# A change to a kernel

A Trainium2 kernel in raw Bass. Each change is traced through the code before it is run; then its result is given, and at the end why.

## The inputs

From the reference program:

~~~python
D_MODEL = 1024
BATCH = 1
SEQ = 128
DEPTH = 2
DEC_BATCH = 1
DEC_SEQ = 512
PAST_LEN = 128
GRID_W = 64
N_MIXERS = 2
N_ATTN_LAYERS = (DEPTH + 1) // 2
N_SSM_LAYERS = DEPTH // 2
N_HEADS = 16
N_KV_HEADS = 4
HEAD_DIM = 64
Q_WIDTH = N_HEADS * HEAD_DIM
KV_WIDTH = N_KV_HEADS * HEAD_DIM
WINDOW = 128
BLOCK = 128
ROPE_BASE = 10000.0
SSM_WIDTH = D_MODEL
SSM_GROUP = 16
N_GROUPS = SSM_WIDTH // SSM_GROUP
STATE = 64
SSM_CHUNK = 128
D_FF = -(-8 * D_MODEL // (3 * 256)) * 256
DN_ALPHA = (2 * DEPTH) ** 0.25
DN_BETA = (8 * DEPTH) ** -0.25
LN_EPS = 1e-5
NEG_INF = -1e30
kernel_name = "hybrid_swa_s5_diffusion_step"
~~~

The reference program's inputs, by name, type and shape:

~~~text
x_prompt: float32 [1, 128, 1024]
x_sample: float32 [1, 512, 1024]
cache_k: float32 [1, 1, 128, 4, 64]
cache_v: float32 [1, 1, 128, 4, 64]
state_ssm_re: float32 [1, 1, 2, 64, 64]
state_ssm_im: float32 [1, 1, 2, 64, 64]
c: float32 [1, 1024]
c_ctx: float32 [1024]
w_ada: float32 [2, 1024, 6144]
b_ada: float32 [2, 6144]
ln_g: float32 [2, 2, 1024]
ln_b: float32 [2, 2, 1024]
w_qkv: float32 [1, 1024, 1536]
w_o: float32 [1, 1024, 1024]
attn_sink: float32 [1, 16]
ssm_w_in: float32 [1, 1024, 1024]
ssm_lam_re: float32 [1, 2, 64, 64]
ssm_lam_im: float32 [1, 2, 64, 64]
ssm_log_dt: float32 [1, 2, 64]
ssm_b_re: float32 [1, 2, 64, 64, 16]
ssm_b_im: float32 [1, 2, 64, 64, 16]
ssm_c_re: float32 [1, 2, 64, 16, 64]
ssm_c_im: float32 [1, 2, 64, 16, 64]
ssm_d: float32 [1, 1024]
ssm_w_glu: float32 [1, 1024, 2048]
ssm_w_out: float32 [1, 1024, 1024]
ffn_w1: float32 [2, 1024, 2816]
ffn_w3: float32 [2, 1024, 2816]
ffn_w2: float32 [2, 2816, 1024]
~~~

## The kernel

This version passes the check below. Parts that the changes do not touch are left out, as marked.

~~~python
from contextlib import ExitStack, nullcontext
import numpy as np
import concourse.bass as bass
from concourse import mybir
ACT = mybir.ActivationFunctionType
ALU = mybir.AluOpType
F32 = mybir.dt.float32
F32R = mybir.dt.float32r
P = 128
D = 1024
KT = D // P
CTX = 128
LAT = 512
TOK = CTX + LAT
# ... lines 15 to 18 left out
HD = 64
# ... lines 20 to 22 left out
CHUNK = 8
NCHUNK = TOK // CHUNK
CCH = CTX // CHUNK
LCH = LAT // CHUNK
ALPHA = 4.0 ** 0.25
LN_EPS = 1e-5
SCALE = HD ** -0.5
NEG = -1e30
# ... lines 31 to 36 stand in the diff
for _ph, (_f0, _n) in enumerate(PHASES):
    STAGES += [(f"up0{_ph}", 2 * _n), (f"down0{_ph}", 8)]
STAGES += [("win", 8), ("glu", 16), ("wout", 8)]
for _ph, (_f0, _n) in enumerate(PHASES):
# ... lines 41 to 43 left out
for _name, _n in STAGES:
    BASE[_name], COUNT[_name] = _at, _n
    _at += _n
PANELS = _at
# ... lines 48 to 54 stand in the diff
PAIRS_BEFORE, _at = {}, 0
for _name, _n in STAGES:
    PAIRS_BEFORE[_name] = _at
    if _name.startswith("up") or _name == "glu":
# ... lines 59 to 90 left out
        self.eng, self.sem, self.n, self.i, self.per = eng, sem, 0, None, 0
# ... lines 92 to 102 left out
def hybrid_step(nc, I, O):
    ctx = ExitStack()
    with ctx:
        def psum(name, shape):
            return ctx.enter_context(nc.psum_tensor(name, shape, F32))
        def sem(name):
            return ctx.enter_context(nc.semaphore(name))
        top = [((nc.sbuf_base + 63) // 64) * 64]
        def place(name, shape, dt=F32, at=None):
            size = int(np.prod(shape[1:])) * 4
            size = (size + 31) // 32 * 32
            where = top[0] if at is None else at
            t = nc.alloc_sbuf_tensor_at(name, shape, dt, offset=where)
            if at is None:
                top[0] += size
            return t, where + size
# ... lines 119 to 121 left out
        RAW = sb("RAW", [P, SLOTS, KT, P])
        WH = sb("WH", [P, SLOTS, KT, P], F32R)
        WL = sb("WL", [P, SLOTS, KT, P], F32R)
        IDENT = sb("IDENT", [P, P])
# ... lines 126 to 129 left out
        MODS = sb("MODS", [P, 2, MODQ, 2])
        SC = sb("SC", [P, KT, QUAD])
# ... lines 132 to 138 left out
        XH = sb("XH", [P, KT, TOK], F32R)
        xl_at = top[0]
        XL = sb("XL", [P, KT, TOK], F32R)
# ... lines 142 to 149 left out
        PIVOT, e = place("PIVOT", [P, TOK], at=e)
        SQA, _e = place("SQA", [P, 3, TOK], at=common_end + 12 * 4 * TOK)
        SQB, _e = place("SQB", [P, 3, TOK], at=xl_at + 4 * 4 * TOK)
        YT, e = place("YT", [P, 2, TOK], at=common_end + 2 * 4 * TOK)
        XM, e = place("XM", [P, 2, TOK], at=e)
        RSTD, e = place("RSTD", [P, TOK], at=e)
        RT, e = place("RT", [P, TOK], at=e)
        STD, ln_end = place("STD", [P, TOK], at=e)
# ... lines 158 to 160 left out
        assert ada_end <= ln_end
        ADA2, e = place("ADA2", [P, SLOTS, 2, 4 * P], at=e)
        ADA3, e = place("ADA3", [P, SLOTS, 2, 4 * P], at=e)
        assert e <= nc.sbuf_usable_end, (e, nc.sbuf_usable_end)
# ... lines 165 to 175 stand in the diff
        ROPE, e = place("ROPE", [P, 2, LAT], at=e)
        SWAP, e = place("SWAP", [P, LAT], at=e)
# ... lines 178 to 184 stand in the diff
        KM, e = place("KM", [P, GCH], at=e)
        BB, e = place("BB", [P, 2, GROUPS, GCH], at=ffn_end)
        CT, e = place("CT", [P, 2, KT, P], at=e)
# ... lines 188 to 193 left out
        assert e <= nc.sbuf_usable_end, (e, nc.sbuf_usable_end)
# ... lines 195 to 215 left out
        ADAX, _e = place("ADAX", [P, SLOTS, 2, 4 * P], at=xh_at)
        BTX, _e = place("BTX", [P, 3, 8, 2, P], at=xh_at)
# ... lines 218 to 220 left out
        UT, _e = place("UT", [P, SLOTS, TOK], at=e)
        CPL, e = place("CPL", [P, 2, 2, 2, 4, P], at=st_end)
        TOEP, e = place("TOEP", [P, 2, 8, P], at=e)
        YC, _e = place("YC", [NCHUNK, CHUNK, P], at=e)
# ... lines 225 to 235 left out
        M_SCR = nc.dram_tensor("m_scratch", (2, 2, SLOTS, MODQ * P), F32, kind="Internal").ap()
        K_SCR = nc.dram_tensor("k_scratch", (GROUPS, 2 * GCH, 15 * GCH), F32, kind="Internal").ap()
        U_SCR = nc.dram_tensor("u_scratch", (D, TOK), F32, kind="Internal").ap()
# ... lines 239 to 241 left out
        assert e <= nc.sbuf_usable_end, (e, nc.sbuf_usable_end)
        PS = psum("PS", [P, 8, 512])
        PSF = PS[:, :, :].rearrange("p b n -> p (b n)")
        def halves(bank):
            return PS[:, bank:bank + 2, 0:HALF]
        def by_half(ap):
# ... lines 248 to 253 stand in the diff
        pe_done = sem("pe_done")
        psum_free = sem("psum_free")
        silu_done = sem("silu_done")
# ... lines 257 to 277 left out
        ada_done = sem("ada_done")
# ... lines 279 to 285 left out
        ln_m, ln_off, ln_var = sem("ln_m"), sem("ln_off"), sem("ln_var")
        ln_sq, ln_sqsum, ln_ms, ln_std = sem("ln_sq"), sem("ln_sqsum"), sem("ln_ms"), sem("ln_std")
        ln_y, ln_x = sem("ln_y"), sem("ln_x")
# ... lines 289 to 294 stand in the diff
        ATTN_DMAS = 5
        (lam_in, ssm_in, ssm_a, ssm_v, ssm_t, bb_ready, g_ready, kern_ps, ks_copied, ks_ready, bp_ready, bt_ps, bt_ready,
         inc_ps, inc_a, inc_v, scan_t, scan_done, ent_a, ent_v, own_ps, own_out, y_ps, y_ready, yt_ps, fin_ps,
# ... lines 298 to 310 left out
        def panel_parts(name, i, u):
# ... lines 312 to 322 left out
            if name.startswith("up"):
                layer, ph = int(name[2]), int(name[3])
                w = I["ffn_w1" if u % 2 == 0 else "ffn_w3"][layer].rearrange("(k p) n -> p k n", p=P)
                return [(full, w[:, :, bass.ds(PHASES[ph][0] * P + 256 * i + P * (u // 2), P)])]
            if name.startswith("down"):
                layer, ph = int(name[4]), int(name[5])
# ... lines 329 to 337 left out
        def load_turn(sp, name, i, first=False, after_ada=0):
            for u in range(SLOTS):
                n = BASE[name] + SLOTS * i + u
                if after_ada:
                    sp.wait_ge(ada_done, after_ada - SLOTS + 1 + u)
                elif not first:
                    sp.wait_ge(hi_ready, n - SLOTS + 1)
                    sp.wait_ge(lo_ready, n - SLOTS + 1)
                parts = panel_parts(name, i, u)
                for dst, src in parts:
                    sp.dma_start(dst, src).then_inc(raw_in[u], 64 // len(parts))
# ... lines 349 to 351 left out
        def load_first_ada(sp):
            w = I["w_ada"][0].rearrange("(u k p) n -> u p k n", p=P, u=SLOTS)
            for group in range(GROUPS_IN[0]):
# ... lines 355 to 380 stand in the diff
                nc.scalar.wait_ge(pe_done, n - SLOTS + 1)
            nc.scalar.activation(WH[:, u], RAW[:, u], ACT.Copy).then_inc(hi_ready, 1)
        def split_lo(n, u):
            nc.vector.wait_ge(hi_ready, n + 1)
            nc.vector.tensor_tensor(WL[:, u], RAW[:, u], WH[:, u].bitcast(F32), ALU.subtract).then_inc(lo_ready, 1)
        def stage_loop(eng, name, body):
            trips = COUNT[name] // SLOTS
            if name in UNROLLED:
                for i in range(trips):
                    body(i, False)
            elif BASE[name] + COUNT[name] == PANELS:
                with loop(eng, trips - 1) as i:
                    body(i, False)
                body(trips - 1, True)
# ... lines 395 to 399 left out
        def pe_stage(pe, name, moving_h, moving_l, kt=KT, ready=None, count=0, paced=False):
# ... lines 401 to 410 left out
            def split_panel(n):
# ... lines 412 to 418 left out
                pe.wait_ge(hi_ready, n + 1)
                pe.wait_ge(lo_ready, n + 1)
            if paced:
                for u in range(SLOTS):
                    split_panel(base + u)
                for k in range(held):
                    pe.wait_ge(ready, count + k + 1)
                    for u in range(SLOTS):
                        tile(u, k)
            else:
                for u in range(2):
                    split_panel(base + u)
                    for k in range(held):
                        if u == 0:
                            pe.wait_ge(ready, count + k + 1)
# ... lines 434 to 438 left out
            for u in range(SLOTS):
# ... lines 440 to 442 left out
                for k in range(0 if whole else held, kt):
                    if u == 0:
                        pe.wait_ge(ready, count + k + 1)
                    ins = tile(u, k)
                ins.then_inc(pe_done, 1)
            def turn(i):
                for u in range(SLOTS):
                    if normed and u == 2:
                        pe.wait_ge(ln_pivot, norm_after.index(base + 8) + 1)
# ... lines 452 to 465 left out
            if name in UNROLLED:
                for i in range(COUNT[name] // SLOTS - 1):
                    turn(i)
            else:
                with loop(pe, COUNT[name] // SLOTS - 1) as i:
# ... lines 471 to 491 stand in the diff
        ADA_PARTS = [(0, 0, 2, 3, 0), (0, 2, 6, 7, 0), (1, 0, 2, 7, P), (1, 2, 6, 0, 0)]
        GROUPS_IN = [4, 12, 16, 24]
        def act_rows(group, bank):
            a = nc.scalar
            a.wait_ge(ada_done, SLOTS * group + SLOTS)
            if group > GROUPS_IN[0]:
                a.wait_ge(rows_out, 32 * (group - GROUPS_IN[0]))
            elif group:
                a.wait_ge(rows_t, group)
            a.activation(ROWS[:, :], PS[:, bank, :], ACT.Copy).then_inc(rows_read, 1)
        def pool_ada(part):
            g = nc.gpsimd
            layer, first, end, bank, c0 = ADA_PARTS[part]
            for group in range(GROUPS_IN[part - 1], GROUPS_IN[part]):
                g.wait_ge(rows_read, group + 1)
                at = SLOTS * P * group - MODQ * P * layer
                for s in range(2):
                    g.dma_start(M_SCR[layer, s][:, at:at + SLOTS * P], ROWS[s:P:QUAD, :]).then_inc(rows_out, 16)
            g.wait_ge(rows_out, 32 * (GROUPS_IN[part] - GROUPS_IN[0]))
# ... lines 511 to 513 left out
            for s in range(2):
                for u in range(SLOTS):
                    row = (2 * u + s) * n
                    g.dma_start(MT[row % P:row % P + n, part % 2, row // P], M_SCR[layer, s, u].rearrange("(q p) -> q p", p=P)
                                [first * KT:end * KT, :]).then_inc(mt_in, 16)
        def pe_first_mods(pe):
            def columns(group):
                pe.wait_ge(rows_read, group + 1)
# ... lines 522 to 531 left out
        def pe_mods(pe, part):
            layer, first, end, bank, c0 = ADA_PARTS[part]
            n = 2 * (end - first) * KT
            pe.wait_ge(mt_in, 16 * 2 * SLOTS * part)
            pe.wait_ge(rows_read, GROUPS_IN[max(part, 2)])
# ... lines 537 to 552 left out
        def pe_norm(pe, q):
            if q == 0:
                pe.wait_ge(ssm_a, 7)
            bank = 0 if q < 3 else 6
# ... lines 557 to 576 left out
        v_link = vchain.link
        def act_gated(name, func):
            base = BASE[name]
            def body(i, last):
                for c in range(2):
                    n = base + SLOTS * i + 2 * c
                    nc.scalar.wait_ge(pe_done, n + 1)
                    nc.scalar.activation(by_half(GT[:, c, :]), halves(4 * c), func).then_inc(silu_done, 1)
                    if not last:
                        split_hi(n + SLOTS, 2 * c, ada=ada_before(name))
                        split_hi(n + SLOTS + 1, 2 * c + 1, ada=ada_before(name))
                    nc.scalar.wait_ge(psum_free, n + 2)
                    nc.scalar.activation(HH[:, bass.ds(2 * i + c, 1), :].rearrange("p a t -> p (a t)"),
                                         HT[:, c, :], ACT.Copy).then_inc(hid_hi, 1)
                    if name in UNROLLED:
                        act_after_pair(name, 2 * i + c)
            stage_loop(nc.scalar, name, body)
        def dve_gated(name, pairs_before):
            base = BASE[name]
            def body(i, last):
                for c in range(2):
                    n = base + SLOTS * i + 2 * c
                    pair = pairs_before + 2 * i + c
                    nc.vector.wait_ge(silu_done, pair + 1)
                    nc.vector.wait_ge(pe_done, n + 2)
                    if pairs_before:
                        nc.vector.wait_ge(hid_lo, pair - 1)
                    nc.vector.tensor_tensor(by_half(HT[:, c, :]), halves(4 * c + 2), by_half(GT[:, c, :]),
                                            ALU.mult).then_inc(psum_free, 2)
                    if not last:
                        split_lo(n + SLOTS, 2 * c)
                        split_lo(n + SLOTS + 1, 2 * c + 1)
                    nc.vector.wait_ge(hid_hi, pair + 1)
                    one = bass.ds(2 * i + c, 1)
                    nc.vector.tensor_tensor(HL[:, one, :].rearrange("p a t -> p (a t)"), HT[:, c, :],
                                            HH[:, one, :].rearrange("p a t -> p (a t)").bitcast(F32),
                                            ALU.subtract).then_inc(hid_lo, 1)
                    if name in UNROLLED:
                        dve_after_pair(name, 2 * i + c)
            stage_loop(nc.vector, name, body)
        def act_split_only(name):
            base = BASE[name]
            def body(i, last):
                for u in range(SLOTS):
                    if not last:
                        split_hi(base + SLOTS * i + u + SLOTS, u, ada=ada_before(name))
                if name in ("down00", "down01") and i == 0:
                    store_kernels(SUMS_AFTER[name, 0])
# ... lines 625 to 666 left out
        def dve_residual(name, layer, gate):
            base = BASE[name]
            v = nc.vector
            def body(i, last):
                for u in range(SLOTS):
                    n = base + SLOTS * i + u
                    nc.vector.wait_ge(pe_done, n + 1)
                    tile = X[:, bass.ds(SLOTS * i + u, 1), :].rearrange("p a t -> p (a t)")
                    col = MODS[:, layer, bass.ds(gate * KT + SLOTS * i + u, 1), :].rearrange("p a s -> p (a s)")
                    for s, b, cols, where in stream_parts(layer == 1):
                        if layer == 0:
                            src, dst = PS[:, 2 * u + b, cols], tile[:, where]
                        else:
                            src = PS[:, 2 * u + b, 0:HALF].rearrange("p (t c) -> p t c", c=NCHUNK)[:, :, cols]
                            dst = tile[:, HALF * b:HALF * b + HALF].rearrange("p (t c) -> p t c", c=NCHUNK)[:, :, cols]
                        ins = nc.vector.scalar_tensor_tensor(out=dst, in0=src, scalar=col[:, s:s + 1], in1=dst,
                                                             op0=ALU.mult, op1=ALU.add)
                    ins.then_inc(psum_free, 1)
                    if not last:
                        split_lo(n + SLOTS, u)
                if name in ("down00", "down01") and i == 0:
                    dve_sums(SUMS_AFTER[name, 0])
                    dve_kernels(KERNELS_AFTER[name, 0])
            stage_loop(nc.vector, name, body)
        def dve_residual_norm(name, layer, gate, q):
# ... lines 692 to 694 left out
            def residual(k):
                v.wait_ge(pe_done, base + k + 1)
                col = MODS[:, layer, gate * KT + k, :]
# ... lines 698 to 759 left out
        def dve_store(name, dest):
            base = BASE[name]
            def body(i, last):
                for u in range(SLOTS):
                    n = base + SLOTS * i + u
                    nc.vector.wait_ge(pe_done, n + 1)
                    nc.vector.tensor_copy(by_half(dest[:, bass.ds(SLOTS * i + u, 1), :].rearrange("p a t -> p (a t)")),
                                          halves(2 * u)).then_inc(psum_free, 1)
                    if not last:
                        split_lo(n + SLOTS, u)
# ... lines 770 to 779 left out
        def dve_mods(part):
            v = nc.vector
            layer, first, end, bank, c0 = ADA_PARTS[part]
# ... lines 783 to 787 left out
            else:
                v.wait_ge(rows_t, GROUPS_IN[0])
# ... lines 790 to 807 left out
        def dve_norm(q):
            v = nc.vector
            bank = 0 if q < 3 else 6
            s = lambda i: NS[:, i, :]
            v.wait_ge(ln_mean, 2 * q + 2)
            v.tensor_copy(s(0), PS[:, bank, 0:5]).then_inc(ln_s, 1)
# ... lines 814 to 832 left out
        def dve_norm_scale(q, k):
# ... lines 834 to 841 left out
            v.scalar_tensor_tensor(out=YT[:, k % 2, :], in0=X[:, k, :], scalar=PV1[:, 2 * MODQ + KT * q + k:2 * MODQ + KT * q + k + 1],
                                   in1=RSTD[:, :] if k else PSF[:, 2048:2048 + TOK], op0=ALU.mult, op1=ALU.mult).then_inc(ln_y, 1)
        def act_norm(q):
# ... lines 845 to 850 left out
            a.activation(ACC[:, :], PSF[:, 1024:1024 + TOK], ACT.Copy).then_inc(ln_m, 1)
# ... lines 852 to 870 left out
        def dve_normed(q, r, layer, shift):
            v = nc.vector
            def low(k):
                v.wait_ge(xm_ready, KT * r + k + 1)
                v.wait_ge(xh_ready, KT * r + k + 1)
                v.tensor_tensor(XL[:, k, :], XM[:, k % 2, :], XH[:, k, :].bitcast(F32), ALU.subtract).then_inc(xl_ready, 1)
# ... lines 877 to 899 left out
        def act_normed(q, r, layer, shift):
            a = nc.scalar
            for k in range(KT):
# ... lines 903 to 908 left out
                if k == 0:
                    a.activation(RSTD[:, :], PSF[:, 2048:2048 + TOK], ACT.Copy).then_inc(ln_m, 1)
# ... lines 911 to 913 left out
        def dve_modulate(r, layer, shift, before):
            v = nc.vector
            def low(k):
                v.wait_ge(xh_ready, KT * r + k + 1)
                v.tensor_tensor(XL[:, k, :], XM[:, k % 2, :], XH[:, k, :].bitcast(F32), ALU.subtract).then_inc(xl_ready, 1)
# ... lines 919 to 932 left out
        def act_high(r, k):
            a = nc.scalar
            a.wait_ge(xm_ready, KT * r + k + 1)
            a.activation(XH[:, k, :], XM[:, k % 2, :], ACT.Copy).then_inc(xh_ready, 1)
        def dve_norm_modulate(q, r, layer, shift):
            dve_norm(q)
            dve_normed(q, r, layer, shift)
        def act_norm_modulate(q, r, layer, shift):
            act_norm(q)
            act_normed(q, r, layer, shift)
# ... lines 943 to 949 stand in the diff
        def first_key(block):
            return max(block - 1, 0)
        def pe_attention_start(pe):
            pe.wait_ge(psum_free, qkv_end)
            pe.wait_ge(attn_in, 16 * ATTN_DMAS)
            t = lambda bank, col, src: nc.tensor.transpose(PS[:, bank, P * col:P * col + P], src, IDENT[:, :])
            for bank in range(2):
                for b in range(2):
                    for d in range(2):
                        c0 = CTX + P * (2 * bank + b)
                        ins = t(bank, 2 * b + d, QKVT[:, 10 + d, c0:c0 + P])
                ins.then_inc(att_t, 1)
            for d in range(2):
                t(2, d, QKVT[:, 10 + d, 0:CTX])
# ... lines 964 to 968 left out
        def act_attention_start():
            a = nc.scalar
            for bank in range(2):
                a.wait_ge(att_t, bank + 1)
                a.activation(VN[:, 1 + 2 * bank:3 + 2 * bank, :].rearrange("p b d -> p (b d)"), PS[:, bank, :],
                             ACT.Copy).then_inc(att_kv, 1)
            a.wait_ge(att_t, 3)
            a.activation(VN[:, 0, :], PS[:, 2, 0:2 * P], ACT.Copy).then_inc(att_kv, 1)
            a.activation(KN[:, :], PS[:, 2, 2 * P:4 * P], ACT.Copy).then_inc(att_kv, 1)
            a.wait_ge(att_t, 4)
            a.activation(KCT[:, :, :].rearrange("p b d -> p (b d)"), PS[:, 3, 0:2 * P], ACT.Copy).then_inc(att_kv, 1)
        SWAP_HALVES = [(p + 16) % 32 for p in range(32)]
        def dve_rotate(out, src, cos, sin, swap):
            v = nc.vector
            v_link(v.stream_shuffle(swap, src, SWAP_HALVES))
            v_link(v.tensor_tensor(swap, swap, sin, ALU.mult))
            v_link(v.tensor_tensor(out, src, cos, ALU.mult))
            return v.tensor_tensor(out, out, swap, ALU.add)
        def dve_attention_start():
            v = nc.vector
            v.wait_ge(psum_free, qkv_end)
            v.wait_ge(attn_in, 16 * ATTN_DMAS)
# ... lines 991 to 1005 stand in the diff
            first = 4 * P if block == 0 else 0
            return MASK[:, first:first + P * key_tiles(block)]
        def dve_queries(t):
# ... lines 1009 to 1025 stand in the diff
                                       scale=1.0, scalar=-3.0e38, op0=ALU.add, op1=ALU.max,
                                       accum_out=STAT[:, 0, c + j:c + j + 1]).then_inc(att_max, 1)
            v.wait_ge(att_max, 4 * t + 4)
            row = lambda r: by_head(STAT[:, r, c:c + 4])
            sink = SINK[:, 8 * B:8 * B + 8].rearrange("p (h j) -> p j h", h=2)[:, 2 * pair:2 * pair + 2, :]
            v_link(v.scalar_tensor_tensor(out=row(1), in0=row(0), scalar=SCALE, in1=sink, op0=ALU.mult, op1=ALU.max))
            v_link(v.tensor_scalar(row(2), row(1), -1.0, None, ALU.mult))
# ... lines 1033 to 1039 stand in the diff
            for j in range(4):
                v.tensor_scalar(S[:, c + j, 0:width], S[:, c + j, 0:width], STAT[:, 7, c + j:c + j + 1], None,
                                ALU.mult).then_inc(att_p, 1)
# ... lines 1043 to 1066 stand in the diff
                a.activation(S[:, c + j, 0:width], S[:, c + j, 0:width], ACT.Exp, bias=STAT[:, 2, c + j:c + j + 1],
# ... lines 1068 to 1095 stand in the diff
                        pe.wait_ge(att_max, 4 * (t - 1) + 2 * j + h + 1)
                    rows = slice(HD * h, HD * h + HD)
                    keys = QKVT[rows, 8 + B, 0:CTX] if block is None else KCT[rows, B, :]
                    ins = nc.tensor.matmul(PS[:, 2 * j + h, 0:P], queries(block, B)[rows, 2 * pair + j, :], keys,
                                           start=True, stop=True)
                    if block is None:
                        ins.then_inc(att_s, 1)
                for h in range(2 if block is not None else 0):
                    rows = slice(HD * h, HD * h + HD)
                    first = P * first_key(block)
                    nc.tensor.matmul(PS[:, 2 * j + h, P:P * kt], QR[rows, (t // 2) % 2, 2 * pair + j, :],
                                     KR[rows, B, first:first + P * (kt - 1)], start=True, stop=True).then_inc(att_s, 1)
# ... lines 1108 to 1116 stand in the diff
                    if 4 * t + j >= 2:
# ... lines 1118 to 1138 stand in the diff
            chn.link(eng.tensor_tensor(t1, ar, br, ALU.mult))
            chn.link(eng.tensor_tensor(t2, ai, bi, ALU.mult))
            chn.link(eng.tensor_tensor(out_re, t1, t2, ALU.subtract))
            chn.link(eng.tensor_tensor(t1, ar, bi if minus_bi is None else minus_bi, ALU.mult))
            chn.link(eng.tensor_tensor(t2, ai, br, ALU.mult))
            return eng.tensor_tensor(out_im, t1, t2, ALU.add if minus_bi is None else ALU.subtract)
        def pool_ssm_start(g):
            g.wait_ge(att_ol, len(STEPS))
            by_group = lambda a: a.rearrange("d g p -> g d p")
            g.dma_start(LAM[:, 0], by_group(I["ssm_lam_re"][0])).then_inc(lam_in, 16)
            g.dma_start(LAM[:, 1], by_group(I["ssm_lam_im"][0])).then_inc(lam_in, 16)
            g.dma_start(GM[:, 4], by_group(I["state_ssm_re"][0, 0])).then_inc(lam_in, 16)
            g.dma_start(GM[:, 5], by_group(I["state_ssm_im"][0, 0])).then_inc(lam_in, 16)
            for d in range(2):
                g.dma_start(LDT[:, d:d + 1], I["ssm_log_dt"][0, d].rearrange("(g a) -> g a", a=1)).then_inc(lam_in, 16)
            for r, nm in enumerate(("re", "im")):
                for d in range(2):
                    rows = slice(STATE * d, STATE * d + STATE)
                    g.dma_start(BB[rows, r], I["ssm_b_" + nm][0, d].rearrange("g p m -> p g m")).then_inc(ssm_in, 16)
# ... lines 1158 to 1162 left out
            for s in range(4):
                src = I["ssm_d"][0:1, :].rearrange("a (b g n) -> a b g n", g=4, n=GCH)[:, :, s, :]
                g.dma_start(DB[32 * s:32 * s + GCH], src.to_broadcast([GCH, ITEMS, GCH])).then_inc(ssm_in, 16)
# ... lines 1166 to 1176 left out
        def act_ssm_start(piece):
            a = nc.scalar
            if piece == 0:
                a.wait_ge(ssm_t, 1)
                a.activation(AC[:, :, :], PS[:, 0, 0:6 * GROUPS].rearrange("p (a g) -> p a g", g=GROUPS), ACT.Copy).then_inc(ssm_a, 1)
                return
            for n in range(2 * piece - 2, 2 * piece):
                a.wait_ge(ssm_t, 2 + n)
                a.activation(CT[:, n // 2, 4 * (n % 2):4 * (n % 2) + 4, :].rearrange("p a n -> p (a n)"),
                             PS[:, 2 + n if piece == 1 else 4 + n, :], ACT.Copy).then_inc(ssm_a, 1)
        def act_powers():
            a = nc.scalar
            a.wait_ge(ssm_v, 4)
            a.activation(POWX[0:64, :, 1:10, :], POW[0:64], ACT.Copy).then_inc(ssm_a, 1)
            a.activation(POWX[0:64, :, 0, :], POW[0:64, :, 0, :], ACT.Copy).then_inc(ssm_a, 1)
            a.activation(POWX[64:P, :, 0:9, :], POW[64:P][:, :, ::-1, :], ACT.Copy).then_inc(ssm_a, 1)
            a.activation(POWX[64:P, :, 9, :], POW[64:P, :, 0, :], ACT.Copy).then_inc(ssm_a, 1)
# ... lines 1194 to 1269 left out
        def pe_ssm_start(pe, u):
# ... lines 1271 to 1277 left out
            if u >= 2:
                pe.wait_ge(psum_free, BASE["wo"] + (8 if u == 3 else 4 + u))
                first = 6 if u == 3 else 2
# ... lines 1281 to 1285 left out
        def dve_kernels(b):
            v = nc.vector
            T, slot, half = b // 2, b % 2, slice(64 * (b % 2), 64 * (b % 2) + 64)
# ... lines 1289 to 1295 left out
            if b >= 2:
                v.wait_ge(kern_ps, b - 1)
                v.wait_ge(cp_out[slot], 32 * (b // 2))
# ... lines 1299 to 1348 left out
        def act_item(b, bank):
# ... lines 1350 to 1358 left out
            a.activation(KS[:, 0:7 * GCH], PS[:, bank, 0:7 * GCH], ACT.Copy).then_inc(ks_copied, 1)
            a.activation(KM[:, :], PS[:, bank, 7 * GCH:P], ACT.Copy).then_inc(ks_copied, 1)
            a.activation(KS[:, 7 * GCH:15 * GCH], PS[:, bank + 1, 0:P], ACT.Copy).then_inc(ks_copied, 1)
# ... lines 1362 to 1425 left out
        def load_scan_time(sp):
            w = I["w_ada"][1].rearrange("(u k p) n -> u p k n", p=P, u=SLOTS)
            last = {2: 0, 3: 1, 4: 2, 5: 3, 6: 4, 7: 6}
            for i in range(NB):
# ... lines 1430 to 1436 left out
                for u in range(SLOTS):
# ... lines 1438 to 1442 left out
                    col = P * (ADA_SECOND - MODQ + SLOTS * i)
# ... lines 1444 to 1451 left out
        def pe_ssm(pe):
            pe.wait_ge(psum_free, BASE["win"] + KT)
            for T in range(NB):
# ... lines 1455 to 1459 left out
                for g in range(8):
                    for r in range(2):
                        c0 = 256 * (g % 2) + P * r
# ... lines 1463 to 1476 left out
            for T in range(NB + 1):
# ... lines 1478 to 1488 left out
                if T:
# ... lines 1490 to 1494 left out
                    pe.wait_ge(rows_read, GROUPS_IN[3])
# ... lines 1496 to 1529 left out
        def act_ssm():
# ... lines 1531 to 1538 left out
            for T in range(NB):
                if T >= 2:
                    a.wait_ge(own_ps, T + 1)
                    a.activation(YP[T][:, :, :], PS[0:NCHUNK, 4:6, :], ACT.Copy).then_inc(own_out, 1)
                act_rows(GROUPS_IN[2] + T, 7)
            a.wait_ge(scan_done, 1)
            a.wait_ge(ada_done, ADA_SECOND + SLOTS * (SCAN_APART[-1] + 1))
            for T in range(4):
                entering(a, T, entering_views()[0::2], ent_a)
            for T in range(NB + 1):
                if T < 2:
# ... lines 1550 to 1552 left out
                    a.activation(YC[:, :].rearrange("c t (g n) -> c g t n", n=GCH), chunk_sums(T), ACT.Copy).then_inc(y_ready, 1)
# ... lines 1554 to 1559 left out
            a.activation(FIN[:, :, :].rearrange("g r n -> g (r n)"), PS[0:GROUPS, 2, 0:2 * P], ACT.Copy).then_inc(fin_ready, 1)
            a.wait_ge(y_ps, NB)
            for m in range(KT):
                a.wait_ge(gelu_done, m + 1)
                a.activation(XH[:, m, :], YIN[:, m, :], ACT.Copy).then_inc(gelu_hi, 1)
        def dve_ssm():
# ... lines 1566 to 1599 left out
            v.wait_ge(ada_done, ADA_SECOND + SLOTS * (SCAN_APART[-1] + 1))
# ... lines 1601 to 1611 left out
            for m in range(KT):
                v.wait_ge(gelu_hi, m + 1)
                v.tensor_tensor(XL[:, m, :], YIN[:, m, :], XH[:, m, :].bitcast(F32), ALU.subtract).then_inc(gelu_lo, 1)
# ... lines 1615 to 1628 left out
        def out_pieces(b):
            pieces, i = [], P * b
            while i < P * b + P:
                t, c = divmod(i, NCHUNK)
                stop = min(P * b + P, i - c + (CCH if c < CCH else NCHUNK))
                dst, c0 = (O["y_prompt"], c) if c < CCH else (O["y_sample"], c - CCH)
# ... lines 1635 to 1664 left out
        block = ctx.enter_context(nc.Block())
        @block.sync
        def _(sp):
            rows = [(0, 0, I["b_ada"].rearrange("l (q p) -> (l q) p", p=P)),
                    (0, 96, I["ln_g"].rearrange("l i (k p) -> (l i k) p", p=P)),
                    (1, 0, I["ln_b"].rearrange("l i (k p) -> (l i k) p", p=P)),
                    (1, 32, I["c_ctx"].rearrange("(k p) -> k p", p=P)),
                    (1, 40, I["c"].rearrange("b (k p) -> (b k) p", p=P)),
                    (1, 48, I["ssm_d"].rearrange("b (k p) -> (b k) p", p=P))]
            for t, r, src in rows:
                sp.dma_start(SV[r:r + src.shape[0], t, :], src).then_inc(small_in, 16)
            sp.dma_start(IDENT[:, :], I["k_ident"]).then_inc(const_in, 16)
            load_first_ada(sp)
            load_turn(sp, "qkv", 0, after_ada=SLOTS)
# ... lines 1679 to 1686 stand in the diff
                    for m in range(KT):
                        store_u(sp, m)
                        if m < SLOTS:
                            load_gate_panel(sp, m)
# ... lines 1691 to 1703 left out
        def _(a):
# ... lines 1705 to 1708 left out
            a.activation(PV1[:, :], PS[:, 0, 0:P], ACT.Copy).then_inc(pv_ready, 1)
            a.activation(PV2[:, :], PS[:, 1, 0:56], ACT.Copy).then_inc(pv_ready, 1)
            a.wait_ge(pv_ready, 2)
            a.wait_ge(memset_done, 3)
            a.activation(SC[:, :, 0:2].rearrange("p k s -> p s k"), PV2[:, 32:48].rearrange("p (s k) -> p s k", s=2), ACT.Silu).then_inc(silu_c, 1)
            for k in range(KT):
                a.wait_ge(x_t, k + 1)
                a.activation(X[:, k, :], PSF[:, XBANK(k) * 512:XBANK(k) * 512 + TOK], ACT.Copy).then_inc(x_ready, 1)
# ... lines 1717 to 1722 left out
            a.dma_start(MASK[:, :], I["k_masks"]).then_inc(attn_in, 16)
            a.dma_start(ROPE[:, 0, :], I["k_rope"][0]).then_inc(attn_in, 16)
            a.dma_start(ROPE[:, 1, :], I["k_rope"][1]).then_inc(attn_in, 16)
            a.dma_start(CK[:, :], I["cache_k"][0, 0].rearrange("s h d -> s (h d)")).then_inc(attn_in, 16)
            a.dma_start(CV[:, :], I["cache_v"][0, 0].rearrange("s h d -> s (h d)")).then_inc(attn_in, 16)
            a.dma_start(SINK[:, :], I["attn_sink"][0:1, :].to_broadcast([P, HEADS])).then_inc(sink_in, 16)
# ... lines 1729 to 1755 left out
        def _(v):
            nc.vector.memset(MEANW[:, :], 1.0 / D).then_inc(memset_done, 1)
            nc.vector.memset(ONE[:, :], 1.0).then_inc(memset_done, 1)
            nc.vector.memset(SC[:, :, :], 0.0).then_inc(memset_done, 1)
# ... lines 1760 to 1803 left out
        def _(g):
# ... lines 1805 to 1816 left out
            g.dma_start(GAIN[:, :], I["ln_g"].rearrange("l i n -> (l i) n")[3:4, :].to_broadcast([P, D])).then_inc(gains_in, 16)
            g.dma_start(OFFSET[:, :], I["ln_b"].rearrange("l i n -> (l i) n")[3:4, :].to_broadcast([P, D])).then_inc(gains_in, 16)
        @block.tensor
        def _(pe):
# ... lines 1821 to 1823 left out
            nc.tensor.transpose(PS[:, 1, 0:56], SV[0:56, 1, :], IDENT[0:56, 0:56]).then_inc(sv_t, 1)
# ... lines 1825 to 1842 left out
            pe.wait_ge(att_ol, len(STEPS))
# ... lines 1844 to 1870 left out
~~~

## The check

Each version is built for the chip and then run in the instruction-level simulator with its race detector on. The run must end, and the outputs must be finite and agree with the reference within bounds. A version can fail by a data race, a semaphore race, a deadlock, NaN or inf, wrong values, a read of memory that it has not written, or a refusal by the build. The simulator fills memory that was never written with NaN and refuses most reads of bytes that still belong to an earlier tile.

## Change 1, to the kernel above

~~~diff
--- before.py
+++ after.py
@@ -31,6 +31,7 @@
 SLOTS = 4
 MODQ = 6 * KT
 QUAD = P // SLOTS
+AHEAD = 3
 PHASES = [(0, 8), (8, 8), (16, 6)]
 assert sum(_n for _, _n in PHASES) * P == FF
 STAGES = [("qkv", 12), ("wo", 8)]
@@ -48,7 +49,8 @@
 ADA = 2 * MODQ
 ADA_FIRST, ADA_SECOND = 2 * KT, MODQ + 2 * KT
 ADA_SECOND_AT, ADA_THIRD_AT = BASE["wo"] + SLOTS, BASE["glu"] + SLOTS
-ADA_APART = ADA_FIRST - SLOTS
+ADA_APART = ADA_SECOND - SLOTS
+ADA_RING = SLOTS + 2
 SCAN_APART = (1, 3, 5)
 def ada_before(name):
     return SLOTS if name == "qkv" else ADA_SECOND - ADA_APART if BASE[name] < BASE["glu"] else ADA - ADA_APART - SLOTS * len(SCAN_APART)
@@ -165,11 +167,13 @@
         ADA_BUF = [RAW[:, :].rearrange("p u k m -> p u (k m)").rearrange("p u (k n) -> p u k n", k=2),
                    ADA1[:, :], ADA2[:, :], ADA3[:, :]]
         QKVT, e = place("QKVT", [P, 12, TOK], at=common_end)
+        ADAQ, _e = place("ADAQ", [P, ADA_RING - SLOTS, 2, 4 * P], at=e - 4 * 4 * TOK)
+        assert _e <= e
         VN, e = place("VN", [P, 5, 2 * P], at=e)
         KR, e = place("KR", [P, 2, LAT], at=e)
         KCT, e = place("KCT", [P, 2, P], at=e)
         QR, e = place("QR", [P, 2, 4, P], at=e)
-        S, e = place("S", [P, 8, 4 * P], at=e)
+        S, e = place("S", [P, AHEAD * 4, 4 * P], at=e)
         PT, e = place("PT", [P, 4, 4, P], at=e)
         KN, _e = place("KN", [P, 2 * P], at=e - 4 * 2 * P)
         MASK, e = place("MASK", [P, 7 * P], at=e)
@@ -178,7 +182,8 @@
         CK, e = place("CK", [P, 2 * P], at=e)
         CV, e = place("CV", [P, 2 * P], at=e)
         SINK, e = place("SINK", [P, HEADS], at=e)
-        STAT, e = place("STAT", [P, 8, 8], at=e)
+        STAT, e = place("STAT", [P, 8, AHEAD * 4], at=e)
+        assert e <= nc.sbuf_usable_end, (e, nc.sbuf_usable_end)
         xh_at = common_end - 4 * 512 - 2 * KT * TOK * 4
         Q1, _e = place("Q1", [P, CHUNK, 4, GCH], at=rows_at)
         KS, e = place("KS", [P, 15 * GCH], at=mt_at)
@@ -248,6 +253,7 @@
             return ap.rearrange("p (h t) -> p h t", h=2)
         ada_in = [sem(f"ada_in{g}") for g in range(3)]
         ada_x = sem("ada_x")
+        ring_in = [sem(f"ring_in{u}") for u in range(ADA_RING)]
         raw_in = [sem(f"raw_in{u}") for u in range(SLOTS)]
         hi_ready = sem("hi_ready")
         lo_ready = sem("lo_ready")
@@ -289,6 +295,7 @@
         out_t, out_a, out_v = sem("out_t"), sem("out_a"), sem("out_v")
         out_dma = sem("out_dma")
         kv_out = sem("kv_out")
+        att_keys = sem("att_keys")
         (att_t, att_kv, att_qrot, att_s, att_max, att_stat, att_exp, att_p, att_tr, att_pt,
          att_pv, att_oh, att_ol) = [sem("att_" + x) for x in (
              "t", "kv", "qrot", "s", "max", "stat", "exp", "p", "tr", "pt", "pv", "oh", "ol")]
@@ -355,26 +362,24 @@
                 for u in range(SLOTS):
                     sp.dma_start(ADA_BUF[group][:, u], w[u][:, :, SLOTS * P * group:SLOTS * P * group + SLOTS * P]
                                  ).then_inc(raw_in[u] if group == 0 else ada_in[group - 1], 64)
-        def load_ada(sp, first, count, dense=None):
-            layer, col = divmod(first, MODQ)
-            w = I["w_ada"][layer].rearrange("(u k p) n -> u p k n", p=P, u=SLOTS)
-            def body(i, peeled=False):
-                for u in range(SLOTS):
-                    if not peeled:
-                        sp.wait_ge(ada_done, first + SLOTS * i + u - SLOTS + 1)
-                    elif dense:
-                        sp.wait_ge(hi_ready, dense - SLOTS + 1 + u)
-                        sp.wait_ge(lo_ready, dense - SLOTS + 1 + u)
-                    src = w[u][:, :, bass.ds(SLOTS * P * i + P * col, SLOTS * P)]
-                    sp.dma_start(RAW[:, u].rearrange("p k m -> p (k m)").rearrange("p (k n) -> p k n", k=2), src
-                                 ).then_inc(raw_in[u], 64)
-            if dense is None:
-                with sp.Fori(0, count // SLOTS) as i:
-                    body(i)
-            else:
-                body(0, peeled=True)
-                with sp.Fori(1, count // SLOTS) as i:
-                    body(i)
+        def ring_panel(p):
+            slot = p % ADA_RING
+            return (ADAQ[:, slot - SLOTS] if slot >= SLOTS else
+                    RAW[:, slot].rearrange("p k m -> p (k m)").rearrange("p (k n) -> p k n", k=2))
+        def load_ada_ring(sp):
+            for p in range(ADA_SECOND - ADA_FIRST):
+                slot = p % ADA_RING
+                if p < SLOTS:
+                    sp.wait_ge(hi_ready, ADA_SECOND_AT - SLOTS + 1 + p)
+                    sp.wait_ge(lo_ready, ADA_SECOND_AT - SLOTS + 1 + p)
+                elif p < ADA_RING:
+                    sp.wait_ge(att_keys, 2)
+                    sp.wait_ge(att_s, 4 * 4)
+                else:
+                    sp.wait_ge(ada_done, ADA_FIRST + p - ADA_RING + 1)
+                layer, col = divmod(ADA_FIRST + p - p % SLOTS, MODQ)
+                w = I["w_ada"][layer].rearrange("(u k p) n -> u p k n", p=P, u=SLOTS)
+                sp.dma_start(ring_panel(p), w[p % SLOTS][:, :, P * col:P * col + SLOTS * P]).then_inc(ring_in[slot], 64)
         def split_hi(n, u, ada, first=False):
             nc.scalar.wait_ge(raw_in[u], (n - u) * 16 + 64 + ada * 16)
             if not first:
@@ -471,21 +476,25 @@
                     turn(i)
         def pe_ada(pe, group, bank):
             a = SLOTS * group
-            before = 0 if a < ADA_FIRST else ADA_SECOND_AT if a < ADA_SECOND else ADA_THIRD_AT
+            before = 0 if a < ADA_SECOND else ADA_THIRD_AT
             if group:
                 pe.wait_ge(rows_read, group)
             scan = group - GROUPS_IN[2]
             apart = sum(i < scan for i in SCAN_APART)
+            ring = SLOTS * (group - GROUPS_IN[0]) if GROUPS_IN[0] <= group < GROUPS_IN[2] else None
             buf = ADAX[:, :] if scan in SCAN_APART else ADA_BUF[group if group < GROUPS_IN[0] else 0]
             for k in range(2):
                 for u in range(SLOTS):
-                    if k == 0 and 0 < group < GROUPS_IN[0]:
+                    if k == 0 and ring is not None:
+                        pe.wait_ge(ring_in[(ring + u) % ADA_RING], 64 * ((ring + u) // ADA_RING + 1))
+                    elif k == 0 and 0 < group < GROUPS_IN[0]:
                         pe.wait_ge(ada_in[group - 1], 64 * SLOTS)
                     elif k == 0 and scan in SCAN_APART:
                         pe.wait_ge(ada_x, 64 * SLOTS * (apart + 1))
                     elif k == 0:
                         pe.wait_ge(raw_in[u], 64 * (group + 1 - apart) + 16 * before - (16 * ADA_APART if group else 0))
-                    ins = nc.tensor.matmul(PS[QUAD * u:QUAD * u + QUAD, bank, :], SC[:, 2 * u + k, :], buf[:, u, k],
+                    ins = nc.tensor.matmul(PS[QUAD * u:QUAD * u + QUAD, bank, :], SC[:, 2 * u + k, :],
+                                           buf[:, u, k] if ring is None else ring_panel(ring + u)[:, k],
                                            start=(k == 0), stop=(k == 1))
                     if k == 1:
                         ins.then_inc(ada_done, 1)
@@ -943,7 +952,7 @@
         qkv_end = BASE["wo"]
         STEPS = [(block, B, pair) for block in (None, 0, 1, 2, 3) for B in range(2) for pair in range(2)]
         HEADS_OF = [(j, h) for j in range(2) for h in range(2)]
-        ADA_STEPS = list(range(4, 16))
+        ADA_STEPS = [1, *range(3, 14)]
         assert len(ADA_STEPS) == GROUPS_IN[2] - GROUPS_IN[0]
         def key_tiles(block):
             return 1 if block is None else 4 if block in (1, 2) else 3
@@ -991,15 +1000,15 @@
             v.wait_ge(sink_in, 16)
         def dve_keys(B):
             v = nc.vector
-            v_link(dve_rotate(KR[:, B, :], QKVT[:, 8 + B, CTX:TOK], ROPE[:, 0, :], ROPE[:, 1, :], SWAP[:, :]))
+            dve_rotate(KR[:, B, :], QKVT[:, 8 + B, CTX:TOK], ROPE[:, 0, :], ROPE[:, 1, :], SWAP[:, :]).then_inc(att_keys, 1)
         def queries(block, B):
             first = 0 if block is None else block * P + CTX
             return QKVT[:, 4 * B:4 * B + 4, bass.ds(first, P)]
         def attended(T, block, B, pair):
             first = 0 if block is None else block * P + CTX
             return T[:, 4 * B + 2 * pair:4 * B + 2 * pair + 2, first:first + P]
-        def pv_out():
-            return PS[:, 6, 0:2 * P]
+        def pv_out(t):
+            return PS[:, 6, 2 * P * (t % 2):2 * P * (t % 2) + 2 * P]
         def by_head(row):
             return row.rearrange("p (j h) -> p j h", h=2)
         def mask(block):
@@ -1009,17 +1018,17 @@
             block, B, pair = STEPS[t]
             v, turn = nc.vector, t // 2
             tok = slice(block * P, block * P + P)
-            cos = ROPE[:, 0, tok].unsqueeze(1).to_broadcast([P, 4, P])
-            sin = ROPE[:, 1, tok].unsqueeze(1).to_broadcast([P, 4, P])
+            cos = ROPE[:, 0, tok].unsqueeze(1).to_broadcast([P, 2, P])
+            sin = ROPE[:, 1, tok].unsqueeze(1).to_broadcast([P, 2, P])
             if turn >= 4:
-                v.wait_ge(att_s, 8 * (turn - 2) + 8)
-            dve_rotate(QR[:, turn % 2, :, :], queries(block, B), cos, sin,
-                       SWAP[:, :].rearrange("p (a t) -> p a t", a=4)).then_inc(att_qrot, 1)
+                v.wait_ge(att_s, 4 * (t - 4) + 4)
+            dve_rotate(QR[:, turn % 2, 2 * pair:2 * pair + 2, :], queries(block, B)[:, 2 * pair:2 * pair + 2], cos, sin,
+                       SWAP[:, 0:2 * P].rearrange("p (a t) -> p a t", a=2)).then_inc(att_qrot, 1)
         def dve_mask(t):
             block, B, pair = STEPS[t]
-            v, width, c = nc.vector, P * key_tiles(block), 4 * (t % 2)
-            if t >= 2:
-                v.wait_ge(att_tr, 4 * (t - 2) + 4)
+            v, width, c = nc.vector, P * key_tiles(block), 4 * (t % AHEAD)
+            if t >= AHEAD:
+                v.wait_ge(att_tr, 4 * (t - AHEAD) + 4)
             for j in range(4):
                 v.wait_ge(att_s, 4 * t + j + 1)
                 v.tensor_tensor_reduce(out=S[:, c + j, 0:width], in0=PS[:, j, 0:width], in1=mask(block),
@@ -1033,7 +1042,7 @@
             v.tensor_tensor(row(3), sink, row(1), ALU.subtract).then_inc(att_stat, 1)
         def dve_normalize(t):
             block, B, pair = STEPS[t]
-            v, width, c = nc.vector, P * key_tiles(block), 4 * (t % 2)
+            v, width, c = nc.vector, P * key_tiles(block), 4 * (t % AHEAD)
             v.wait_ge(att_exp, 5 * t + 5)
             v_link(v.tensor_tensor(STAT[:, 6, c:c + 4], STAT[:, 4, c:c + 4], STAT[:, 5, c:c + 4], ALU.add))
             v_link(v.reciprocal(STAT[:, 7, c:c + 4], STAT[:, 6, c:c + 4]))
@@ -1043,24 +1052,25 @@
         def dve_attended(t):
             block, B, pair = STEPS[t]
             nc.vector.wait_ge(att_oh, t + 1)
-            nc.vector.tensor_tensor(attended(XL, block, B, pair), pv_out().rearrange("p (j q) -> p j q", j=2),
+            nc.vector.tensor_tensor(attended(XL, block, B, pair), pv_out(t).rearrange("p (j q) -> p j q", j=2),
                                     attended(XH, block, B, pair).bitcast(F32), ALU.subtract).then_inc(att_ol, 1)
         def dve_attention():
             dve_mask(0)
+            dve_mask(1)
             for t in range(len(STEPS)):
                 dve_normalize(t)
                 if t:
                     dve_attended(t - 1)
-                if t + 1 < len(STEPS):
-                    dve_mask(t + 1)
                 if t < 2:
                     dve_keys(t)
-                if t + 2 < len(STEPS) and t % 2 == 0 and STEPS[t + 2][0] is not None:
-                    dve_queries(t + 2)
+                if 4 <= t + 3 < len(STEPS):
+                    dve_queries(t + 3)
+                if t + 2 < len(STEPS):
+                    dve_mask(t + 2)
             dve_attended(len(STEPS) - 1)
         def act_exp(t):
             block, B, pair = STEPS[t]
-            a, width, c = nc.scalar, P * key_tiles(block), 4 * (t % 2)
+            a, width, c = nc.scalar, P * key_tiles(block), 4 * (t % AHEAD)
             a.wait_ge(att_stat, t + 1)
             a.activation(STAT[:, 5, c:c + 4], STAT[:, 3, c:c + 4], ACT.Exp).then_inc(att_exp, 1)
             for j in range(4):
@@ -1068,28 +1078,33 @@
                              scale=SCALE, accum_out=STAT[:, 4, c + j:c + j + 1]).then_inc(att_exp, 1)
         def act_attention():
             a = nc.scalar
+            def high(t):
+                block, B, pair = STEPS[t]
+                a.wait_ge(att_pv, t + 1)
+                a.activation(attended(XH, block, B, pair), pv_out(t).rearrange("p (j q) -> p j q", j=2), ACT.Copy).then_inc(att_oh, 1)
             act_exp(0)
+            act_exp(1)
             for t, (block, B, pair) in enumerate(STEPS):
                 kt = key_tiles(block)
                 if t:
-                    a.wait_ge(att_pv, t)
+                    high(t - 1)
                 if t == 4:
                     a.wait_ge(kv_out, 32)
                 for i, (j, h) in enumerate(HEADS_OF):
                     a.wait_ge(att_tr, 4 * t + i + 1)
                     a.activation(PT[:, 0:kt, 2 * h + j, :], PS[:, 4 + i % 2, 0:P * kt].rearrange("p (k q) -> p k q", k=kt),
                                  ACT.Copy).then_inc(att_pt, 1)
-                if t + 1 < len(STEPS):
+                if t - 1 in ADA_STEPS:
+                    act_rows(GROUPS_IN[0] + ADA_STEPS.index(t - 1), 7)
+                if 2 <= t + 1 < len(STEPS):
                     act_exp(t + 1)
-                if t in ADA_STEPS:
-                    act_rows(GROUPS_IN[0] + ADA_STEPS.index(t), 7)
-                a.wait_ge(att_pv, t + 1)
-                a.activation(attended(XH, block, B, pair), pv_out().rearrange("p (j q) -> p j q", j=2), ACT.Copy).then_inc(att_oh, 1)
+            high(len(STEPS) - 1)
         def pe_scores(pe, t):
             block, B, pair = STEPS[t]
             kt = key_tiles(block)
-            if pair == 0 and block is not None:
-                pe.wait_ge(att_qrot, 2 * block + B + 1)
+            if block is not None:
+                pe.wait_ge(att_keys, B + 1)
+                pe.wait_ge(att_qrot, t - 3)
             for j in range(2):
                 for h in range(2):
                     if t:
@@ -1108,9 +1123,8 @@
         def pe_attention(pe):
             pe.wait_ge(att_kv, 5)
             pe_scores(pe, 0)
+            pe_scores(pe, 1)
             for t, (block, B, pair) in enumerate(STEPS):
-                if t + 1 < len(STEPS):
-                    pe_scores(pe, t + 1)
                 kt = key_tiles(block)
                 for j in range(4):
                     pe.wait_ge(att_p, 4 * t + j + 1)
@@ -1118,21 +1132,23 @@
                         pe.wait_ge(att_pt, 4 * t + j - 1)
                     for k in range(kt):
                         ins = nc.tensor.transpose(PS[:, 4 + j % 2, P * k:P * k + P],
-                                                  S[:, 4 * (t % 2) + j, P * k:P * k + P], IDENT[:, :])
+                                                  S[:, 4 * (t % AHEAD) + j, P * k:P * k + P], IDENT[:, :])
                     ins.then_inc(att_tr, 1)
-                if t in ADA_STEPS:
-                    pe_ada(pe, GROUPS_IN[0] + ADA_STEPS.index(t), 7)
+                if t + 2 < len(STEPS):
+                    pe_scores(pe, t + 2)
                 pe.wait_ge(att_pt, 4 * t + 4)
-                if t:
-                    pe.wait_ge(att_ol, t)
+                if t >= 2:
+                    pe.wait_ge(att_ol, t - 1)
                 for k in range(kt):
                     val = VN[:, 0, :] if block is None else CV[:, :] if k == 0 else VN[:, first_key(block) + k, :]
                     for h in range(2):
                         c0 = P * B + HD * h
-                        ins = nc.tensor.matmul(pv_out()[HD * h:HD * h + HD], val[:, c0:c0 + HD],
+                        ins = nc.tensor.matmul(pv_out(t)[HD * h:HD * h + HD], val[:, c0:c0 + HD],
                                                PT[:, k, 2 * h:2 * h + 2, :].rearrange("p j q -> p (j q)"),
                                                start=(k == 0), stop=(k == kt - 1))
                 ins.then_inc(att_pv, 1)
+                if t in ADA_STEPS:
+                    pe_ada(pe, GROUPS_IN[0] + ADA_STEPS.index(t), 7)
         NB = GROUPS // 8
         FWD, BWD = slice(0, STATE), slice(STATE, P)
         def complex_mult(eng, chn, out_re, out_im, ar, ai, br, bi, t1, t2, minus_bi=None):
@@ -1679,8 +1695,7 @@
             load_turn(sp, "qkv", 1)
             load_turn(sp, "qkv", 2)
             load_turn(sp, "wo", 0)
-            load_ada(sp, ADA_FIRST, MODQ - ADA_FIRST, dense=ADA_SECOND_AT)
-            load_ada(sp, MODQ, ADA_SECOND - MODQ)
+            load_ada_ring(sp)
             load_turn(sp, "wo", 1, after_ada=ADA_SECOND)
             for name, _n in STAGES[2:]:
                 if name == "glu":
~~~

### Trace

1. Hunks in order.
- Constants: `AHEAD = 3`; `ADA_APART` goes from 12 to 60; `ADA_RING = 6`.
- Space: `ADAQ` over the last four QKVT tiles, `S` with 12 slots, `STAT` with 12 columns, a new space assert.
- Semaphores: six `ring_in`, and `att_keys`.
- `load_ada` becomes `load_ada_ring`; `pe_ada` reads ring panels for groups 4 to 15.
- `ADA_STEPS` becomes 1 and 3 to 13.
- `dve_keys` increments `att_keys` and drops `v_link`; `pv_out(t)` alternates halves of bank 6; `dve_queries` rotates half a QR turn; slots go by `t % AHEAD`.
- The DVE and PE attention loops run scores two steps ahead. `pv` waits on `att_ol` `t - 1` instead of `t`.
- The SP body calls `load_ada_ring`.

2. Raw counts. `ADA_FIRST`=16 and `ADA_SECOND`=64. `ada_before` gives 4 for qkv, 64-60=4 up to glu, then 96-60-12=24. Through `raw_in` come group 0 (4 panels) and five of the eight scan groups (20), so 24 agrees. For group 16 `pe_ada` waits for 64*17-960=128 plus the dense panels, which is two ada turns; group 18 with apart=1 gives 192, three turns. These close.

3. Ring. Panels 0 to 47 map to slots p%6, and groups 4 to 15 consume 4*(group-4)+u.
- Panels 0 to 3 wait for `hi_ready` and `lo_ready` at 13+p, which are the splits of the first wo turn.
- Panel 6 (slot 0) waits for `ada_done` 17: panel 0 after 16 earlier ones. Panel 10 (slot 4) waits for 21, panel 4. Both name the last reader.
- The last panels, 42 to 45, sit in RAW 0 to 3, finishing at 59 to 62; `load_turn("wo", 1, after_ada=64)` waits for 61 to 64. Covered.
- `ring_in[slot]` never has two DMAs in flight, since the next waits for the consumer, and the consumer waits for 64*(p//6+1), a full count.
- Source column for p=32: 16+32=48, so layer 1, column 0. Right.

4. ADAQ bytes. Two slots are 8192 bytes, within the four tiles' 10240, covering tiles 8, 9, 10 and the first 128 columns of tile 11. Who still reads these? Context keys `QKVT[rows, 8 + B, 0:CTX]` are read by steps 0 to 3, closed by `sp.wait_ge(att_s, 4 * 4)`. The V transposes precede those on TensorE, where matmuls complete in order. The rotation's reads are closed by `sp.wait_ge(att_keys, 2)`: the reads of `src` are linked before the final add that increments.

5. Space. S grows by 8192 bytes and STAT by 128. `common_end` is in left-out lines, so the total cannot be formed; the new assert decides it, unseen.

6. Is there a wait cycle?
- DVE starts mask(0), mask(1); PE starts scores 0, 1; ACT starts exp 0, 1.
- Trip t=0: normalize(0), transposes(0), scores(2), PT copies, pv(0); mask(2) waits for scores(2), which need only mask(1).
- Trip t=2: PE scores(4) wait for `att_keys` 1 and `att_qrot` 1; DVE did keys(0) at t=0 and queries(4) at t=1.
- Trip t=10: queries(13) waits for `att_s` 40, scores(9), issued in PE trip 7.
- pv(t) waits for attended(t-2), which DVE reaches in trip t-1 after ACT's `high(t - 2)` in its trip t-1. No circle.
- Ada: group 4 at PE t=1, drained by ACT in trip 2; the last, t=13, drained in trip 14. `pe_ada` group 5 at t=3 waits for `rows_read` 5, given in ACT trip 2.
- Trip 19 has no new scores; `high(19)` and `dve_attended(19)` close it. No deadlock.

7. Slots. mask(t) rewrites S slot t%3 after `att_tr` 4(t-3)+4, the transposes of t-3. QR's half for t was last read by scores t-4, matched by `4 * (t - 4) + 4`. Both hold.

8. Bank 6. pv(t) writes `PS[:, 6, 256*(t%2) ...]` on all partitions, the other half of the same 2 KiB bank that pv(t-1) left for ACT and DVE. Per the Trainium skill's PSUM page, TensorE writing a bank and quadrant while VectorE reads it is an error even at disjoint columns. So is pv(t) ordered after both readers of t-1?
- ACT: in trip t, `high(t - 1)` precedes the PT copies, and ACT is strict FIFO; pv(t) has `pe.wait_ge(att_pt, 4 * t + 4)`. Ordered.
- DVE: in trip t, `dve_normalize(t)` comes first, then `dve_attended(t - 1)`. pv(t) depends on `att_pt`(t), hence `att_tr`(t), hence `att_p`(t), all from normalize(t), which is before the attended read. scores(t+2), issued before pv(t), needs at most `att_max` of mask(t+1), from DVE trip t-1. `pe.wait_ge(att_ol, t - 1)` covers attended(t-2) only.

With t=1: pv(1) has no `att_ol` wait at all, while `dve_attended(0)` waits for `att_oh` 1 and reads bank 6. With t=10: pv(10) waits for `att_ol` 9, attended(8); attended(9) is free. So DVE's read and PE's write of one bank have no order on any path. The old line waited `att_ol` t, which ordered them.

9. A second pair: ACT `high(t)` waits only for `att_pv` t+1, so it may read bank 6 while DVE's attended(t-1) still reads the other half. The skill counts read against read too. For accumulation, `start=(k == 0)` on one half clears bits of the whole bank, but the other half's group is finished by then, so the values survive.

10. SWAP. `dve_keys` lost its link, and in DVE trip 1 `dve_keys(1)` is directly followed by `dve_queries(4)`, whose turn is 2, so no `att_s` wait. Its `stream_shuffle` writes SWAP[0:256] while the add before it reads SWAP, with no semaphore between. Elsewhere a normalize with links separates rotations. The vector page says the next operation normally starts after the pipe drains, which favours a write after a read, but that page gives no semaphore-level order, and `dve_gated` guards a like reuse of HT with `hid_lo`. This is a possible second race.

11. Remaining operands: `ring_panel(...)[:, k]` is a [128, 512] fp32 moving operand, as before; two-tile rotate views match in shape. Nothing illegal appears.

12. Weighing. Ring, counts and waits hold, and no hang is seen. The unordered accesses stand: bank 6 written by pv(t) beside DVE's attended(t-1), present from t=1, and the SWAP reuse in trip 1. Timing would usually keep the bank accesses apart, but no wait does. If bank ordering is judged by bytes alone and same-engine order is accepted, the version would pass; the likelier forecast is a data race on bank 6 or SWAP.

Verdict before the run: it fails with a data race (chance of passing: 40 in 100).

### Result

The version failed with a data race.

~~~text
PsumBankConflict: PSUM bank conflict (core 0): PE WRITE(PS) and the earlier DVE READ(PS) both use PSUM bank 6, partitions 0-31, and nothing orders them: the earlier instruction is DVE instruction #109 and engine PE is only synchronized with DVE instructions through #108.
Prior Instruction I-3273 : DVE TensorTensor wait:S[att_oh]>=1 out=[dt.float32r@XL_66_set:[[5120, 128], [640, 2], [1, 128]]] in=[dt.float32@PS_set+3072:[[4096, 128], [1, 256]], dt.float32@XH_65_set:[[5120, 128], [640, 2], [1, 128]]] op=AluOpType.subtract  update:S[att_ol]++1
Current Instruction I-7751 :  PE Matmult wait:S[att_pt]>=8 out=[dt.float32@PS_set+3328:[[4096, 64], [1, 256]]] in=[dt.float32@PT_96_set:[[2048, 128], [1, 256]], dt.float32@VN_91_set:[[1280, 128], [1, 64]]] start_tensor_calc=True stop_tensor_calc=True tile_size=(128, 64) tile_position=(0, 0) 
~~~

## Trying a fix

Step 8 found it. DVE #109, waiting `att_oh` 1, is `dve_attended(0)`; PE's `att_pt` 8 and offset 3328 mark pv(1). `if t >= 2:` with `att_ol` t - 1 lost their order. Waiting for t also cures step 9; step 10's missing SWAP order needs an `att_keys` wait.

~~~diff
--- before.py
+++ after.py
@@ -1002,4 +1002,5 @@
             v = nc.vector
             dve_rotate(KR[:, B, :], QKVT[:, 8 + B, CTX:TOK], ROPE[:, 0, :], ROPE[:, 1, :], SWAP[:, :]).then_inc(att_keys, 1)
+            v.wait_ge(att_keys, B + 1)
         def queries(block, B):
             first = 0 if block is None else block * P + CTX
@@ -1138,6 +1139,6 @@
                     pe_scores(pe, t + 2)
                 pe.wait_ge(att_pt, 4 * t + 4)
-                if t >= 2:
-                    pe.wait_ge(att_ol, t - 1)
+                if t:
+                    pe.wait_ge(att_ol, t)
                 for k in range(kt):
                     val = VN[:, 0, :] if block is None else CV[:, :] if k == 0 else VN[:, first_key(block) + k, :]
~~~

pv(t) now follows `dve_attended(t - 1)`, and `high(t)` follows pv(t), so no two engines meet in bank 6. No cycle forms: attended(t-1) needs `high(t - 1)` and normalize(t), neither of which needs pv(t). DVE's own `att_keys` wait follows its increment and orders SWAP. The counts and the space stay as they were. The main risk is a fault that this early stop hid, in the ring, the QKVT overlay or the scan stage. Chance of passing: 83 in 100.

The patched version passed the check.

The run confirms that, with both waits in place, the check finds no conflict on bank 6 and nothing behind it; the patched version was not run on a chip. The `att_ol` wait cures the fault. It gives up the overlap of product t with `dve_attended(t - 1)`, so the two halves in `pv_out(t)` no longer buy any. No run tested the `att_keys` wait alone, so a SWAP fault is not proven.

## Why change 1 failed

The rule is on the Trainium skill's PSUM page: TensorE and VectorE must not use one bank and quadrant at the same time, and disjoint columns do not help. Before the change, `if t:` with `pe.wait_ge(att_ol, t)` kept each product behind the last DVE read of the bank. A chip is exposed as well: the page says that the hardware does not arbitrate, and an overlap raises `PSUM_COLLISION`, and the reader mostly gets wrong data. Whether the two would overlap in time is not run.

The trace in hindsight. The forecast was right, and step 8 decided it.

Step 5 rested on the left-out `common_end`; the build reached the simulator, so space sufficed. The result settles one of step 12's two doubts: between two engines in PSUM, the checker goes by bank and quadrant, not by bytes.

Step 9's ACT read beside the DVE read follows from the printed waits, but no run reported it. The patched version orders it through `att_ol`, as `high(t)` follows product t, which follows `dve_attended(t - 1)`. Step 10's SWAP reuse in trip 1 was not reported either. The patched version closes it with `v.wait_ge(att_keys, B + 1)` after the rotation, where the earlier kernel had `v_link`; whether the check would have refused it without that wait stays open.

To carry over. When a PSUM result is double-buffered into two halves of one bank and the wait on its reader is relaxed by a step, check that the writer is still ordered after every other engine's last read of that bank in the quadrants that it writes, not just of the same columns.
